# A change to a kernel

A Trainium2 kernel in Tile. Each change is traced through the code before it is run; then its result is given, and at the end why.

## The inputs

From the reference program:

~~~python
D_MODEL = 1024
BATCH = 1
SEQ = 2048
DEPTH = 2
DEC_BATCH = 8
DEC_SEQ = 8
PAST_LEN = 16384
PAGE_SIZE = 128
N_MIXERS = 2
N_LAYERS_A = (DEPTH + N_MIXERS - 1) // N_MIXERS
N_LAYERS_B = DEPTH // N_MIXERS
A_HEADS = 8
A_DK = 128
A_DV = 128
A_QK = A_HEADS * A_DK
A_VW = A_HEADS * A_DV
A_CONV_CH = 2 * A_QK + A_VW
CONV_W = 4
A_PROJ = A_CONV_CH + A_VW + 2 * A_HEADS
B_HEADS = 4
B_DK = 256
B_DV = 512
B_QK = B_HEADS * B_DK
B_VW = B_HEADS * B_DV
B_PROJ = 2 * B_QK + 2 * B_VW
CHUNK = 64
ROPE_BASE = 10000.0
EPS = 1e-6
F32 = jnp.float32
kernel_name = 'hybrid_gdn_retention_step'
_drawn_inputs = setup_inputs
def setup_inputs(seed: int = 0) -> dict:
    key = jax.random.key(seed)
    ks = jax.random.split(key, 16)
    nrm = jax.random.normal
    dt = jnp.exp(jax.random.uniform(ks[8], (N_LAYERS_A, A_HEADS), F32,
                                    math.log(1e-3), math.log(1e-1)))
    return {
        'x_prompt': nrm(ks[0], (BATCH, SEQ, D_MODEL), F32),
        'x_sample': nrm(ks[1], (DEC_BATCH, DEC_SEQ, D_MODEL), F32),
        'state_gdn_ssm': 0.1 * nrm(ks[2], (N_LAYERS_A, DEC_BATCH, A_HEADS, A_DK, A_DV), F32),
        'state_gdn_conv': nrm(ks[3], (N_LAYERS_A, DEC_BATCH, CONV_W - 1, A_CONV_CH), F32),
        'state_ret': 0.1 * nrm(ks[4], (N_LAYERS_B, DEC_BATCH, B_HEADS, B_DK, B_DV), F32),
        'norm_w': 1.0 + 0.02 * nrm(ks[5], (DEPTH, D_MODEL), F32),
        'w_in_a': nrm(ks[6], (N_LAYERS_A, D_MODEL, A_PROJ), F32) * D_MODEL ** -0.5,
        'conv_w_a': nrm(ks[7], (N_LAYERS_A, CONV_W, A_CONV_CH), F32) * CONV_W ** -0.5,
        'a_log_a': jnp.log(jax.random.uniform(ks[9], (N_LAYERS_A, A_HEADS), F32, 1.0, 16.0)),
        'dt_bias_a': dt + jnp.log(-jnp.expm1(-dt)),
        'onorm_a': 1.0 + 0.02 * nrm(ks[10], (N_LAYERS_A, A_DV), F32),
        'w_out_a': nrm(ks[11], (N_LAYERS_A, A_VW, D_MODEL), F32) * A_VW ** -0.5,
        'w_in_b': nrm(ks[12], (N_LAYERS_B, D_MODEL, B_PROJ), F32) * D_MODEL ** -0.5,
        'onorm_b': 1.0 + 0.02 * nrm(ks[13], (N_LAYERS_B, B_HEADS, B_DV), F32),
        'w_out_b': nrm(ks[14], (N_LAYERS_B, B_VW, D_MODEL), F32) * B_VW ** -0.5,
        'final_norm_w': 1.0 + 0.02 * nrm(ks[15], (D_MODEL,), F32),
    }
def setup_inputs(seed=0):
    import zlib
    import numpy as np
    out = dict(_drawn_inputs(seed))
    spreads = {}
    factors = {'onorm_a': 3.314, 'onorm_b': 6.04, 'final_norm_w': 2.848}
    for name, (base, spread) in spreads.items():
        noise = np.random.default_rng([zlib.crc32(name.encode()), seed]).standard_normal(out[name].shape)
        drawn = base * np.exp(spread * noise) if base else spread * noise
        out[name] = __import__('jax').numpy.asarray(drawn.astype(out[name].dtype))
    for name, factor in factors.items():
        out[name] = (out[name] * factor).astype(out[name].dtype)
    return out
~~~

## The kernel

This version passes the check below. Parts that the changes do not touch are left out, as marked.

~~~python
import math
from contextlib import ExitStack, contextmanager
import numpy as np
import concourse.bass as bass
import concourse.tile as tile
from concourse import mybir
from concourse._compat import with_exitstack
F32 = mybir.dt.float32
F32R = mybir.dt.float32r
AF = mybir.ActivationFunctionType
ALU = mybir.AluOpType
SEQ = 2048
D = 1024
NS = 64
AH = 8
BH = 4
EPS = 1e-6
TB = 512
PAST = 16384.0
_OUTS = lambda S: [
    ("yT", (D, S + NS)),
    ("ssm_p", (AH, 128, 128)),
# ... lines 23 to 29 left out
    def __init__(self, tc):
        self.tc = tc
        self.t = 0.0
        self.tasks = []
    def add(self, gen, prio, deps=(), lat=0.0, hp=0):
        k = _Task(gen, prio, [d for d in deps if d is not None and not d.done], self.t + lat, hp)
        self.tasks.append(k)
        return k
    def _runnable(self):
        return [k for k in self.tasks if all(d.done for d in k.deps)]
    def _step(self, k):
        try:
            if k.hp:
                with self.tc.high_priority(offset=k.hp):
                    k.ready = self.t + next(k.gen)
            else:
                k.ready = self.t + next(k.gen)
        except StopIteration:
            k.done = True
            self.tasks.remove(k)
    def pump(self):
        while True:
            c = [k for k in self._runnable() if k.ready <= self.t]
            if not c:
                return
            self._step(min(c, key=lambda k: (k.prio, k.ready)))
    def wait(self, *ks):
        for k in ks:
            while k is not None and not k.done:
                self.pump()
                if not k.done:
                    self.t = max(self.t, min(x.ready for x in self._runnable()))
    def drain(self):
        while self.tasks:
            self.wait(self.tasks[0])
class _Layer:
    pb = None
class _Task:
    def __init__(self, gen, prio, deps, ready, hp):
        self.gen, self.prio, self.deps, self.ready, self.hp, self.done = gen, prio, deps, ready, hp, False
@with_exitstack
def tile_hybrid(ctx: ExitStack, tc: tile.TileContext, a: dict, S: int):
    nc = tc.nc
    V, ACT, PL = nc.vector, nc.scalar, nc.gpsimd
    NB = S // TB
    SBO = 2
    XC = TB + NS
    pipe = _Pipe(tc)
    def mm(out, lhsT, rhs, start=True, stop=True):
        ins = nc.tensor.matmul(out, lhsT, rhs, start=start, stop=stop)
        n = rhs.free_size()
        pipe.t += (max(0.455 * n, 107.0) if rhs.dtype == F32R else max(1.667 * n, 110.0)) / 1000.0
        if PIN:
            tc.keep_in_program_order(ins)
        return ins
    def tr(out, x):
        p = x.shape[0]
        ins = nc.tensor.transpose(out, x, ident[:p, :p])
        pipe.t += 0.11
        if PIN:
            tc.keep_in_program_order(ins)
    cst = ctx.enter_context(tc.tile_pool(name="cst", bufs=1))
    sb = ctx.enter_context(tc.tile_pool(name="sb", bufs=1))
    dr = ctx.enter_context(tc.tile_pool(name="dr", bufs=1, space=bass.MemoryType.DRAM))
    ab = ctx.enter_context(tc.tile_pool(name="ab", bufs=1))
    ps = ctx.enter_context(tc.tile_pool(name="ps", bufs=1, space=bass.MemoryType.PSUM))
    def pp(name):
        return ps.tile([128, 512], F32, tag="pp", bufs=3, name=name)
    def pf(name):
        return ps.tile([128, 512], F32, tag="f", bufs=2, name=name)
    def pc(name):
        return ps.tile([128, 512], F32, tag="c", bufs=1, name=name)
    def po(name):
        return ps.tile([128, 512], F32, tag="o", bufs=2, name=name)
    def until(task):
        while task is not None and not task.done:
            yield 0.3
    v3 = lambda t, b: t.rearrange("p (a b) -> p a b", b=b)
    blk = lambda t: t.rearrange("p (g s) -> p g s", s=32)[:, :, 0:8]
    oct_ = lambda t: t.rearrange("p (g s) -> p g s", s=8)
    x1p_d = dr.tile([D, S + NS], F32, name="x1p_d")
    x1_d = dr.tile([D, S + NS], F32, name="x1_d")
    x2_d = dr.tile([D, S + NS], F32, name="x2_d")
    sr_d = dr.tile([BH, 128, 1024], F32, name="sr_d")
    wh_d = [dr.tile([24, 128, 1024], F32, name=f"wh_d{h}") for h in range(BH)]
    def const(name, shape, src, pool=cst):
        t = pool.tile(list(shape), F32, name=name)
        nc.sync.dma_start(t, src)
        return t
    mhalf = cst.tile([128, 8], F32, name="mhalf")
    phalf = cst.tile([128, 8], F32, name="phalf")
    PL.memset(mhalf, -0.5)
    ACT.activation(phalf, mhalf, AF.Copy, scale=-1.0)
    pre0 = []
    for k in range(2):
        t = ab.tile([128, 4, XC], F32, tag=f"OG{k}", name=f"x0{k}")
        for j in range(4):
# ... lines 127 to 130 left out
            pre0.append(t[:, j, :])
            if k == 0 and j == 0:
                ones = const("ones", (128, 128), a["masks"][:, 1, :])
    ident = const("ident", (128, 128), a["masks"][:, 0, :])
    nw = const("nw", (128, 2, 8), a["norm_w"])
    ssB = cst.tile([128, NB, 4], F32, name="ssB")
    ssBs = cst.tile([64, 1], F32, name="ssBs")
    wn, xn_, wp = [0, 2], [0, 3, 0], [None]
    B = _Layer()
    def xst(name, wide=True):
        if not wide and xn_[1] == 6:
            k = xn_[2] % 6
            xn_[2] += 1
            if k >= 3:
                return B.pb.tile([128, TB], F32, tag=f"p{k - 3}", name=name)
        else:
            k = xn_[0] % min(xn_[1], 3 if B.pb else 4)
            xn_[0] += 1
        return (pa if k == 3 else sb).tile([128, XC], F32, tag=f"xst{k}", name=name)
    def wtile():
        k = wn[0] % wn[1]
        wn[0] += 1
        return (wp[0] if k == 2 else sb).tile([128, 2, 1024], F32R, tag=f"w{k}", name="w")
    def wload(src):
        raw = sb.tile([128, 1024], F32, tag="wraw", bufs=2, name="wraw")
        w = wtile()
        nc.sync.dma_start(raw, src)
        ACT.copy(w[:, 0, :], raw)
        V.tensor_tensor(w[:, 1, :], raw, w[:, 0, :].bitcast(F32), op=ALU.subtract)
        return w
    def wload_ba():
        raw = sb.tile([128, 1024], F32, tag="wraw", bufs=2, name="wraw")
        w = wtile()
        r3, w3 = v3(raw[:, :512], 64), v3(w[:, 0, :], 128)
        nc.sync.dma_start(raw[:, :512], a["w_ba"])
        ACT.copy(w3[:, :, :64], r3)
        V.tensor_tensor(w3[:, :, 64:], r3, w3[:, :, :64].bitcast(F32), op=ALU.subtract)
        return w
    def split(hi, lo, x):
        ACT.copy(hi, x)
        V.tensor_tensor(lo, x, hi.bitcast(F32), op=ALU.subtract)
    PASSES = ((0, 0), (0, 1), (1, 0))
    def passes(w, k, ba):
        if ba:
            c = 128 * k
            both, hi = (w[:, 0, c : c + 128], 0, 128), (w[:, 0, c : c + 64], 1, 64)
            return (both, hi) if k == 0 else (hi, both)
        return [(w[:, wl, k * 128 : (k + 1) * 128], xl, 128) for wl, xl in PASSES]
    def proj(wk, xk, nk, width, second=pp):
        ss = [(0, width)] if width <= 512 else [(0, width // 2), (width // 2, width)]
        pst = [pp("pp"), second("pp")][: len(ss)]
        for k in range(nk):
            for i, (wl, xl) in enumerate(PASSES):
                for (s, e), p in zip(ss, pst):
                    mm(p[:, : e - s], wk(k, wl), xk(k, xl)[:, s:e],
                       start=(k == 0 and i == 0), stop=(k == nk - 1 and i == 2))
            if k < nk - 1:
                pipe.pump()
        return [(p, s, e) for (s, e), p in zip(ss, pst)]
    def colproj2(ws, xk, width, ba=False):
        h = width // 2
        if width <= 512:
# ... lines 193 to 204 left out
        return pst
    def colproj(src, xk, width, second=pp):
        w = wload(src)
        return proj(lambda k, wl: w[:, wl, k * 128 : (k + 1) * 128], xk, 8, width, second)
    def pieces(pst, lo, hi):
        out = []
        for p, s, e in pst:
            l, h = max(s, lo), min(e, hi)
            if l < h:
                out.append((p[:, l - s : h - s], l - lo, h - lo))
        return out
    def rstd_of(ms, out, rows, n):
        V.tensor_scalar(ms, ms, 1.0 / D, EPS, op0=ALU.mult, op1=ALU.add)
        PL.tensor_tensor(out, ms, mhalf[:rows, :n], op=ALU.pow)
    def bcast_rstd(r, rs, name):
        rb = sb.tile([128, XC], F32, tag="rb", name=name)
        p = pf("rbp")
        for c in range(4):
            tr(p[:, c * 128 : (c + 1) * 128], r[:, c : c + 1].to_broadcast([128, 128]))
        ACT.copy(rb[:, :TB], p)
        if rs is not None:
            p = pf("rbs")
            tr(p[:, :NS], rs.to_broadcast([64, 128]))
            ACT.copy(rb[:, TB:], p[:, :NS])
        return rb
    def build_xn(src, n, layer, rb, width, pre=None):
        xn = []
        for k in range(8):
# ... lines 233 to 239 left out
            t = sb.tile([128, XC], F32, tag="tmp", bufs=2, name="xt")
            V.scalar_tensor_tensor(t[:, :width], xs[:, :width], nw[:, layer, k : k + 1], rb[:, :width],
                                   op0=ALU.mult, op1=ALU.mult)
            if k % 2 == 0:
                xp = sb.tile([128, 2, 2, XC], F32R, tag=f"xn{k // 2}", name=f"xn{k // 2}")
# ... lines 245 to 251 left out
    pa = sa.enter_context(tc.tile_pool(name="pa", bufs=1))
    dA = ctx.enter_context(tc.tile_pool(name="dA", bufs=2, space=bass.MemoryType.DRAM))
# ... lines 254 to 258 left out
    slot = const("slot", (128, 5), a["slot"], pa)
# ... lines 260 to 266 left out
    tail = pa.tile([128, 24, 3], F32, name="tail")
    PL.memset(tail, 0.0)
    CS = dr.tile([24, 128, NS], F32, name="CS")
    ZS = pa.tile([128, AH, NS], F32, name="ZS")
    Sst = []
    for g in range(4):
        s = pa.tile([128, 2, 128], F32, name=f"Sst{g}")
        Sst.append(s)
    stA = [None, None]
    def stats_A(n, cs):
        if cs[0] == 0:
            stA[0] = sb.tile([128, 8], F32, tag="ss", bufs=2, name="ss")
            stA[1] = sb.tile([128, 8], F32, tag="rr", bufs=2, name="rr")
        ss, rr = stA
        for c in cs:
            xt = sb.tile([128, 1024], F32, tag="wraw", bufs=2, name="xnat")
            r0 = n * TB + c * 128
            nc.sync.dma_start(xt, a["x_nat"][r0 : r0 + 128, :])
            ACT.activation(xt, xt, AF.Square, accum_out=ss[:, c : c + 1])
        if cs[-1] == 3:
            rstd_of(ss[:, 0:4], rr[:, 0:4], 128, 4)
    def stats_0(pre):
        acc = sb.tile([128, XC], F32, tag="rb", name="acc0")
# ... lines 290 to 292 left out
        ss = sb.tile([128, 8], F32, tag="ss", bufs=2, name="ss")
        rr = sb.tile([128, 8], F32, tag="rr", bufs=2, name="rr")
# ... lines 295 to 302 left out
    def gates(ba, nq, samp, out):
        N8 = nq * 8
        def sm(name, keep=False):
            tag = ("s_" if samp and keep else "g_") + name
            return pa.tile([128, 4, 8], F32, tag=tag, bufs=1 if samp or not keep else 2, name=name)[:, :nq, :]
# ... lines 308 to 313 left out
        gt = pa.tile([128, 4, 40], F32, tag="gt", name="gt")[:, :nq, :]
# ... lines 315 to 351 left out
        gr = pa.tile([32, 128], F32, tag="gr", name="gr")
        V.tensor_copy(gr[:N8], gtp[:N8, :128])
        Gd = dA.tile([4, 8, 128], F32, tag="Gds" if samp else "Gd", name="Gd")
# ... lines 355 to 358 left out
    def front_k(x, gt, nq, hsl, samp):
        nh = hsl.stop - hsl.start
        QK = x.QK
        u8 = lambda t: v3(t, nh)
        Gb = ab.tile([128, 8, 128], F32, tag="gd", bufs=2, name="Gb")
        for q in range(nq):
            nc.sync.dma_start(Gb[:, q * nh : (q + 1) * nh, :], gt["Gd"][q, hsl].partition_broadcast(128))
        dec = ab.tile([128, 8, 128], F32, tag="gd", bufs=2, name="dec")
        x.Kd = Kd = pa.tile([128, 8, 128], F32, tag="Kd", bufs=2, name="Kd")
        n2 = pa.tile([128, 8], F32, tag="n2", bufs=2, name="n2")
# ... lines 369 to 378 left out
        rc = pa.tile([128, 8], F32, tag="rc", bufs=2, name="rc")
        V.reciprocal(rc, n2)
        Bv = pa.tile([128, 8], F32, tag="Bv", bufs=2, name="Bv")
        V.tensor_tensor(u8(Bv), gt["beta"][:, :, hsl], u8(rc), op=ALU.mult)
        nk = pa.tile([128, 8], F32, tag="nk", bufs=2, name="nk")
        PL.tensor_tensor(nk, n2, phalf, op=ALU.pow)
        kds = pa.tile([128, 8], F32, tag="kds", bufs=2, name="kds")
        V.tensor_tensor(u8(kds), gt["ks"][:, :, hsl], u8(Bv), op=ALU.mult)
        X = ab.tile([128, 8, 128], F32, tag="X", bufs=2, name="X")
# ... lines 388 to 402 left out
        if samp:
            x.el = pa.tile([128, 8, 4], F32, tag="el", name="el")
            V.tensor_copy(x.el.unsqueeze(3), Gb.rearrange("p u (g s) -> p u g s", s=32)[:, :, :, 7:8])
        x.X, x.dec, x.Gb, x.nk, x.kds = X, dec, Gb, nk, kds
    def front_x(x, samp):
        X = x.X
        sl = dA.tile([4, 8, 32, 32], F32, tag="sl", name="sl")
# ... lines 410 to 412 left out
        LP = ab.tile([128, 32, 32], F32, tag="LP", name="LP")
        VP = pa.tile([128, 32, 8], F32, tag="VP", name="VP")
# ... lines 415 to 418 left out
        for m in range(nst):
            n = nst - m
            ncol = m // 4 + 1
            tm = pa.tile([128, 256], F32, tag="tm", name="tm")
# ... lines 423 to 427 left out
        XP = v3(pa.tile([128, 256], F32, tag="tm", name="XP"), 32)
        ACT.copy(XP, VP.rearrange("p r c -> p c r"))
        sx = dA.tile([32, 8, 4, 32], F32, tag="sx", name="sx")
# ... lines 431 to 439 left out
        VD = pa.tile([128, 8, 64], F32, tag="VD", name="VD")
# ... lines 441 to 469 left out
        p2 = v3(po("p4"), 64)
# ... lines 471 to 473 left out
    def front_q(x):
        QK, dec, Gb, kds = x.QK, x.dec, x.Gb, x.kds
        Am = pa.tile([128, 8, 128], F32, tag="Am", name="Am")
        Kd = x.Kd
        eq = pa.tile([128, 8], F32, tag="eq", bufs=2, name="eq")
# ... lines 479 to 496 left out
    def front_v(x, VTq):
        vn = pa.tile([128, 8, 128], F32, tag="vn", name="vn")
# ... lines 499 to 510 left out
    def post(gen):
        posts.append(pipe.add(gen, 1, [posts[-1]]))
    def gdn_on(o, u0, x):
        ss = pa.tile([128, 2], F32, tag="oss", bufs=2, name="oss")
        on = pa.tile([128, 2, 128], F32, tag="on", bufs=2, name="on")
        for j in range(2):
            ACT.activation(on[:, j, :], o[:, j, :], AF.Square, scale=128.0 ** -0.5, accum_out=ss[:, j : j + 1])
        so = pa.tile([128, 2], F32, tag="so", bufs=2, name="so")
        PL.tensor_tensor(so, ss, x.eq[:, u0 : u0 + 2], op=ALU.add)
        PL.tensor_tensor(so, so, mhalf[:, :2], op=ALU.pow)
        V.tensor_tensor(on, o, so.unsqueeze(2).to_broadcast([128, 2, 128]), op=ALU.mult)
        return on
    def gdn_post(on, fin, z=None):
        yield LAT_O
        yield from until(z)
        oT = v3(pf("oT"), 128)
        for j in range(2):
            tr(oT[:, j, :], on[:, j, :])
        fin(oT)
    def chain(n, g, x, gt, OG):
        eGl = gt["eGl"]
        hsl = slice(2 * g, 2 * g + 2)
        S_ = Sst[g]
        QK, X, Am, Kd, vn = x.QK, x.X, x.Am, x.Kd, x.vn
        for c in range(4):
# ... lines 536 to 541 left out
            else:
                for hh in range(2):
                    mm(ks[:, hh, :], QK[:, u0 + hh, 0, :], S_[:, hh, :])
                cy = pa.tile([128, 2, 128], F32, tag="cy", name="cy")
# ... lines 546 to 556 left out
            y = pa.tile([128, 2, 128], F32, tag="y", name="y")
# ... lines 558 to 569 left out
            def fin(oT, c=c):
                og = pa.tile([128, 2, 128], F32, tag="og", bufs=2, name="og")
                tk = slice(c * 128, (c + 1) * 128)
                V.scalar_tensor_tensor(og, oT[:, 0:2], onA[:, 0:1], x.Z[:, :, tk], op0=ALU.mult, op1=ALU.mult)
                split(OG[:, :, 0, tk], OG[:, :, 1, tk], og)
# ... lines 575 to 579 left out
    def sample_cs(ct):
        cs = pa.tile([128, 4, NS], F32, tag="cp", bufs=2, name="cs")
        nc.sync.dma_start(cs, CS[ct : ct + 4].rearrange("c p t -> p c t"))
        return cs
    def sample_qkv(s, x):
        QK = ring(x).rearrange("p a b c -> p (a b c)")[:, :2048].rearrange("p (u t d) -> p u t d", u=8, t=2)
        PL.memset(QK, 0.0)
        for t in range(2):
            cs = sample_cs(8 * (1 - t) + 4 * s)
            for u in range(8):
                tok = slice(32 * (u // 4), 32 * (u // 4) + 32)
                PL.tensor_copy(blk(QK[:, u, t, :]), oct_(cs[:, u % 4, tok]))
        x.QK = QK
    def sample_v(s, q):
        VT = pa.tile([128, TB], F32, tag="acc", bufs=2, name="VTs")
        VT = v3(VT, 128)
        PL.memset(VT, 0.0)
        cs = sample_cs(16 + 4 * s)
        for u in range(4):
            PL.tensor_copy(blk(VT[:, u, :]), oct_(cs[:, u, 32 * q : 32 * q + 32]))
        return lambda u: VT[:, u, :]
    def chain_s(s, x):
        QK, X, Am, Kd, vn = x.QK, x.X, x.Am, x.Kd, x.vn
        for up in range(4):
# ... lines 604 to 624 left out
            cy = pa.tile([128, 2, 128], F32, tag="cy", name="cy")
# ... lines 626 to 632 left out
            y = pa.tile([128, 2, 128], F32, tag="y", name="y")
# ... lines 634 to 639 left out
            for j in range(2):
                st = S4[j]
                ye = pa.tile([128, TB], F32, tag="acc", bufs=2, name="ye")
# ... lines 643 to 651 left out
            def fin(oT, u0=u0, tok=tok):
                for j in range(2):
                    h = 4 * s + (u0 + j) % 4
                    V.scalar_tensor_tensor(oct_(ZS[:, h, tok]), blk(oT[:, j, :]), onA[:, 0:1],
                                           oct_(ZS[:, h, tok]), op0=ALU.mult, op1=ALU.mult)
            post(gdn_post(on, fin))
    def conv_tile(pst, ct, dst, samp):
        acc = pa.tile([128, TB], F32, tag="acc", bufs=2, name="acc")
# ... lines 660 to 671 left out
        p = pa.tile([128, 3 + TB], F32, tag="cp", bufs=2, name="cp")
# ... lines 673 to 680 left out
        if samp:
            (ap, _, _), = pieces(pst, TB, XC)
            q = pa.tile([128, 8, 11], F32, tag="cps", name="cps")
# ... lines 684 to 686 left out
            as_ = pa.tile([128, 8, 8], F32, tag="as", bufs=2, name="as_")
# ... lines 688 to 693 left out
    def outproj_A(n, r, OG):
        width = XC if n == SBO else TB
        acc = sb.tile([128, XC], F32, tag="rb", name="ssacc") if r == 1 else None
# ... lines 697 to 722 left out
    def sqsum(acc, x, k):
        if k == 0:
            ACT.activation(acc, x, AF.Square)
        else:
            t = sb.tile([128, XC], F32, tag="tmp", bufs=2, name="sqt")
            t = t[:, : acc.shape[1]]
            ACT.activation(t, x, AF.Square)
            V.tensor_tensor(acc, acc, t, op=ALU.add)
    def colsum(acc, n, samp):
        p = pf("csum")
        for c in range(4):
            mm(p[:, c : c + 1], acc[:, c * 128 : (c + 1) * 128], ones[:, 0:1])
        V.tensor_copy(ssB[:, n, :], p[:, 0:4])
        if samp:
            mm(p[:64, 4:5], acc[:, TB:XC], ones[:, 0:1])
            V.tensor_copy(ssBs, p[:64, 4:5])
        yield 0.0
# ... lines 740 to 743 left out
    def add_front(x, gt, nq, hsl, samp):
        x.fk = pipe.add(front_k(x, gt, nq, hsl, samp), 3, [x.g, last["fq"]], LAT_E, hp=HP_K)
        x.fx = pipe.add(front_x(x, samp), 2, [x.fk, last["fx"]], hp=HP_X)
        last["fx"] = x.fx
    def add_fq(x):
        x.fq = pipe.add(front_q(x), 4, [x.fk, last["ch"]], LAT_E, hp=HP_Q)
        last["fq"] = x.fq
    zprev = [None]
    slots = [None] * 3
    head = [0]
    def flush_A(keep):
        while len(pend) > keep:
            pn, pr, pair = pend.pop(0)
            for x in pair:
                pipe.wait(x.ch)
                pipe.wait(x.lp)
            outproj_A(pn, pr, [x.OG for x in pair])
            for x in pair:
                x.free = True
    def ring(x):
# ... lines 764 to 771 left out
        slots[k] = x
        x.free = False
        pool = pa if k == 2 else ab
        return pool.tile([128, 2, 2, XC], F32 if x.samp else F32R, tag=f"OG{k}", name=f"OG{k}")
    def z_proj(x, samp):
# ... lines 777 to 780 left out
        x.Z = pa.tile([128, 2, TB], F32, tag="Z", name="Z")
# ... lines 782 to 791 left out
    for n in range(NB):
# ... lines 793 to 801 left out
        ba = sb.tile([128, XC], F32, tag="tmp", bufs=2, name="ba")
# ... lines 803 to 806 left out
        if samp:
            bas = pa.tile([128, 256], F32, tag="tm", name="bas").rearrange("p (q g s) -> p q g s", q=2, s=32)[:104]
# ... lines 809 to 813 left out
        for g in range(4):
# ... lines 815 to 823 left out
            x.QK = ab.tile([128, 8, 2, 128], F32, tag="QK", bufs=2, name="QK")
# ... lines 825 to 840 left out
            VT = pa.tile([128, 2, TB], F32, tag="VT", name="VT")
# ... lines 842 to 872 left out
    def finish_A():
        wn[:], xn_[:2] = [0, 2], [0, 2]
        flush_A(0)
        pipe.drain()
        nc.sync.dma_start(a["conv_p"].rearrange("c p j -> p c j"), tail)
        sa.close()
    gam = a["gam"]
    def open_B():
        finish_A()
        pb = ctx.enter_context(tc.tile_pool(name="pb", bufs=1))
        B.pb = wp[0] = pb
        wn[1] = 3
        B.rsc = const("rsc", (128, 4, 3), a["rsc"], pb)
        B.kms = const("kms", (128, 4, 5), a["kms"], pb)
    onB = const("onB", (128, 4, 4), a["onorm_b"])
    def rope(pair, c, sn, outs, lo, hi, v=lambda t: t):
        for (p0, s, e), (p1, _, _) in zip(pieces(pair[0], lo, hi), pieces(pair[1], lo, hi)):
            rope_to(p0, p1, c[:, s:e], sn[:, s:e], [out(s, e) for out in outs], v)
    def rope_to(p0, p1, c, sn, outs, v=lambda t: t):
        n = c.shape[1]
        for out, (f0, f1), op in ((outs[0], (c, sn), ALU.subtract), (outs[1], (sn, c), ALU.add)):
            t = [sb.tile([128, XC], F32, tag="tmp", bufs=2, name="rt")[:, :n] for _ in range(2)]
            V.tensor_tensor(t[0], p0, f0, op=ALU.mult)
            V.tensor_tensor(t[1], p1, f1, op=ALU.mult)
            V.tensor_tensor(out, v(t[0]), v(t[1]), op=op)
    def rope_in(x, c, sn):
        t = [sb.tile([128, XC], F32, tag="tmp", bufs=2, name="rt")[:, :TB] for _ in range(2)]
        V.tensor_tensor(t[0], x[:, 0], c, op=ALU.mult)
        V.tensor_tensor(t[1], x[:, 1], sn, op=ALU.mult)
        V.tensor_tensor(x[:, 0], x[:, 0], sn, op=ALU.mult)
        V.tensor_tensor(x[:, 1], x[:, 1], c, op=ALU.mult)
        V.tensor_tensor(x[:, 1], x[:, 1], x[:, 0], op=ALU.add)
        V.tensor_tensor(x[:, 0], t[0], t[1], op=ALU.subtract)
    def quads(h):
        qkg = lambda t: [a["w_qkg"][t + i] for i in range(2)]
        out = [(qkg(16 + 4 * h), False), (qkg(18 + 4 * h), False), (qkg(2 * h), False), (qkg(8 + 2 * h), False)]
        return out + [([a["w_v"][h, kp + 2 * i] for i in range(2)], True) for kp in range(2)]
    def quarters(src, vkind):
        if vkind:
            q = [[v3(src[j], 512)[:, :, 256 * i : 256 * i + 256] for i in range(2)] for j in range(2)]
            return q[0][0], q[1][0], q[0][1], q[1][1]
        return [src[j][:, 512 * i : 512 * i + 512] for j in range(2) for i in range(2)]
    def halves_of(src, vkind, u):
        if vkind:
            return [src[j][:, 512 * u + 256 * i : 512 * u + 256 * i + 256] for i in range(2) for j in range(2)]
        return [src[j][:, 512 * i + 256 * u : 512 * i + 256 * u + 256] for j in range(2) for i in range(2)]
    @contextmanager
    def behind():
        traced = nc.cur_bb.bb.instructions
        with ExitStack() as st:
            for e in (ACT, V):
                st.enter_context(tc.issue_after(next(i for i in reversed(traced) if i.engine == e.engine)))
            yield
    def prep(u):
        pb = B.pb
        tag = ("ta", "tb")[u]
        for h, t in ((h, t) for h in range(BH) for t in range(6)):
            src, vkind = quads(h)[t]
            R = pb.tile([128, 4, 256], F32R, tag=tag, bufs=2, name="Rw")
            Sm = pb.tile([128, 4, 256], F32, tag=tag, bufs=2, name="Sm")
            A11, A12, A21, A22 = (R[:, i, :].bitcast(F32) for i in range(4))
            for x, y in zip((A11, A12, A21, A22), halves_of(src, vkind, u)):
                nc.sync.dma_start(x, y)
            yield 10.0
            PL.tensor_tensor(Sm[:, 0], A21, A22, op=ALU.add)
            PL.tensor_tensor(Sm[:, 1], Sm[:, 0], A11, op=ALU.subtract)
            PL.tensor_tensor(Sm[:, 2], A11, A21, op=ALU.subtract)
            PL.tensor_tensor(Sm[:, 3], A12, Sm[:, 1], op=ALU.subtract)
            yield 10.0
            with behind():
                ACT.copy(R, Sm)
                V.tensor_tensor(Sm.bitcast(F32R), Sm, R.bitcast(F32), op=ALU.subtract)
            yield 8.0
            out = wh_d[h][4 * t : 4 * t + 4].rearrange("x p (l v c) -> p x l v c", l=2, v=2)[:, :, :, u, :]
            nc.sync.dma_start(out[:, :, 0], R.bitcast(F32))
            nc.sync.dma_start(out[:, :, 1], Sm)
            yield 8.0
    def wstream(h):
# ... lines 951 to 955 left out
        for i in range(0, len(jobs), 2):
            w, raw = wtile(), None
            for j, (t, x) in enumerate(jobs[i : i + 2]):
                o = w[:, j, :]
                src, vkind = q[t]
                if x < 4:
                    if raw is None:
                        raw = sb.tile([128, 1024], F32, tag="wraw", bufs=2, name="wraw")
                    d = raw[:, 512 * j : 512 * j + 512]
                    nc.sync.dma_start(v3(d, 256) if vkind else d, quarters(src, vkind)[x])
                    split(o[:, :512], o[:, 512:], d)
                else:
                    nc.sync.dma_start(o.bitcast(F32), wh_d[h][4 * t + x - 4])
            for j in range(2):
                yield v3(w[:, j, :], 512)
    def build_halves(n, rb):
        pb = B.pb
        xs_, ts = [None] * 8, [None] * 8
        xn = [None] * 8
        for p in range(4):
            xp = [sb.tile([128, 2, 2, XC], F32R, tag=f"xn{p}", name=f"xn{p}")]
            for j in range(2):
                xn[2 * p + j] = xp[0][:, j]
        T2, T3, N4 = ([pb.tile([128, 2, 2, 256], F32R, tag=t, bufs=2, name=t) for _ in range(2)]
                      for t in ("ta", "tb", "tc"))
        T2, T3, N4 = ([t[kt // 2][:, kt % 2] for kt in range(4)] for t in (T2, T3, N4))
        l, r = slice(0, 256), slice(256, 512)
        for kt in range(4):
            xs, t = [], []
            for k in (kt, kt + 4):
                x = xst("xs")
                nc.sync.dma_start(x[:, :TB], x1_d[k * 128 : (k + 1) * 128, n * TB : (n + 1) * TB])
                y = sb.tile([128, XC], F32, tag="tmp", bufs=2, name="xt")
                V.scalar_tensor_tensor(y[:, :TB], x[:, :TB], nw[:, 1, k : k + 1], rb[:, :TB],
                                       op0=ALU.mult, op1=ALU.mult)
                xs.append(x)
                t.append(y)
            lo_, hi_ = xn[kt], xn[kt + 4]
            split(lo_[:, 0, l], lo_[:, 1, l], t[0][:, l])
            split(hi_[:, 0, :TB], hi_[:, 1, :TB], t[1][:, :TB])
            V.tensor_tensor(xs[0][:, l], t[0][:, r], t[0][:, l], op=ALU.subtract)
            V.tensor_tensor(xs[0][:, r], t[1][:, r], xs[0][:, l], op=ALU.subtract)
            V.tensor_tensor(xs[1][:, l], t[1][:, r], t[0][:, r], op=ALU.subtract)
            V.tensor_tensor(xs[1][:, r], t[1][:, l], xs[0][:, r], op=ALU.subtract)
            split(lo_[:, 0, r], lo_[:, 1, r], xs[0][:, l])
            split(T2[kt][:, 0], T2[kt][:, 1], xs[0][:, r])
            split(T3[kt][:, 0], T3[kt][:, 1], xs[1][:, l])
            split(N4[kt][:, 0], N4[kt][:, 1], xs[1][:, r])
        return dict(
            b11=lambda kt, xl: xn[kt][:, xl, l], t1=lambda kt, xl: xn[kt][:, xl, r],
            b21=lambda kt, xl: xn[kt + 4][:, xl, l], b22=lambda kt, xl: xn[kt + 4][:, xl, r],
            t2=lambda kt, xl: T2[kt][:, xl], t3=lambda kt, xl: T3[kt][:, xl], n4=lambda kt, xl: N4[kt][:, xl])
    def seven(product, c):
        add = lambda e, out, x, y: e.tensor_tensor(out, x, y, op=ALU.add)
        ACT.copy(c[0][0], product("b11"))
        ACT.copy(c[1][1], product("t1"))
        add(V, c[0][1], product("t2"), c[0][0])
        add(V, c[0][0], product("b21"), c[0][0])
        add(V, c[1][0], product("t3"), c[0][1])
        add(PL, c[0][1], c[0][1], c[1][1])
        add(PL, c[1][1], c[1][0], c[1][1])
        add(V, c[0][1], product("b22"), c[0][1])
        add(V, c[1][0], product("n4"), c[1][0])
    def quad(ws, xo, out):
        def product(x):
            w, bank = next(ws), pp("sq")[:, :256]
            for kt in range(4):
                for i, (wl, xl) in enumerate(PASSES):
                    mm(bank, w[:, wl, kt * 128 : (kt + 1) * 128], xo[x](kt, xl),
                       start=(kt == 0 and i == 0), stop=(kt == 3 and i == 2))
                if kt % 2:
                    pipe.pump()
            return bank
        seven(product, [[out[:, i, 256 * j : 256 * j + 256] for j in range(2)] for i in range(2)])
    def vquad(ws, xo, Vt):
        def product(x):
            ww, bank = [next(ws), next(ws)], pp("sv")
            for kt in range(4):
                w = ww[kt // 2]
                for i, (wl, xl) in enumerate(PASSES):
                    for c in range(2):
                        mm(bank[:, c * 256 : (c + 1) * 256], xo[x](kt, xl)[:, c * 128 : (c + 1) * 128],
                           w[:, wl, (kt % 2) * 256 : (kt % 2 + 1) * 256],
                           start=(kt == 0 and i == 0 and c == 0), stop=(kt == 3 and i == 2 and c == 1))
                pipe.pump()
            return v3(bank, 256)
        seven(product, [[Vt[:, 2 * j : 2 * j + 2, 256 * i : 256 * i + 256] for j in range(2)] for i in range(2)])
    def ret_on(o, h, col):
        pb = B.pb
        ss = pb.tile([128, 1], F32, tag="oss", bufs=2, name="oss")
        on = pb.tile([128, 512], F32, tag="on", name="on")
        ACT.activation(on, o, AF.Square, scale=512.0 ** -0.5, accum_out=ss)
        so = pb.tile([128, 1], F32, tag="so", bufs=2, name="so")
        PL.tensor_tensor(so, ss, B.rsc[:, h, col : col + 1], op=ALU.add)
        PL.tensor_tensor(so, so, mhalf[:, :1], op=ALU.pow)
        ACT.activation(on, o, AF.Copy, scale=so)
        return on
    def ret_post(on, fin):
        yield LAT_O
        oT = v3(pf("oT"), 128)
        for d in range(4):
            tr(oT[:, d, :], on[:, d * 128 : (d + 1) * 128])
        fin(oT)
    def ret_prompt(n, h, QR, KR, Vt, GT, OG, S_):
        pb = B.pb
        gC = float(gam[h] ** 128)
        rmask = pb.tile([128, 128], F32, tag="rmk", bufs=2, name="rmk")
        nc.sync.dma_start(rmask, a["rmask"][:, h, :])
        for c in range(4):
            tk = slice(c * 128, (c + 1) * 128)
            first = n == 0 and c == 0
            kT = pf("kT")
            for k in range(2):
                tr(kT[:, k * 128 : (k + 1) * 128], KR[:, k, tk])
            Kt = pb.tile([128, 2, 256], F32R, tag="Kt", name="Kt")
            ACT.activation(Kt[:, 0, :], kT[:, :256], AF.Copy, scale=B.rsc[:, h, 1:2])
            V.scalar_tensor_tensor(Kt[:, 1, :], kT[:, :256], B.rsc[:, h, 1:2], Kt[:, 0, :].bitcast(F32),
                                   op0=ALU.mult, op1=ALU.subtract)
            ap = pc("ap")[:, :128]
            for k in range(2):
                mm(ap, KR[:, k, tk], QR[:, k, tk], start=(k == 0), stop=(k == 1))
            A = pb.tile([128, 128], F32, tag="A", name="A")
            Ah = pb.tile([128, 2, 128], F32R, tag="Ah", name="Ah")
            V.tensor_tensor(A, ap, rmask, op=ALU.mult)
            split(Ah[:, 0], Ah[:, 1], A)
            if not first:
                Qc = pb.tile([128, 2, 2, 128], F32R, tag="Qc", name="Qc")
                split(Qc[:, 0], Qc[:, 1], QR[:, :, tk])
                Sc = [pb.tile([128, 2, 512], F32R, tag=t, name="Sc") for t in ("Vsh", "st")]
                for k in range(2):
                    split(Sc[k][:, 0], Sc[k][:, 1], S_[:, k])
            Vh = pb.tile([128, 2, 512], F32R, tag="Vh", name="Vh")
            split(Vh[:, 0], Vh[:, 1], Vt[:, c])
            yield LAT_R
            o = po("o")
            if not first:
                for k in range(2):
                    for i, (ql, sl) in enumerate(PASSES):
                        mm(o, Qc[:, ql, k], Sc[k][:, sl], start=(k == 0 and i == 0), stop=False)
            for i, (al, vl) in enumerate(PASSES):
                mm(o, Ah[:, al], Vh[:, vl], start=(first and i == 0), stop=(i == 2))
            yield from until(posts[-1])
            on = ret_on(o, h, 0)
            for k in range(2):
                p = po("p") if k == 0 else pf("p")
                for i, (al, vl) in enumerate(PASSES):
                    mm(p, Kt[:, al, k * 128 : (k + 1) * 128], Vh[:, vl], start=(i == 0), stop=(i == 2))
                if first:
                    V.tensor_copy(S_[:, k], p)
                else:
                    V.scalar_tensor_tensor(S_[:, k], S_[:, k], gC, p, op0=ALU.mult, op1=ALU.add)
            def fin(oT, tk=tk):
                og = sb.tile([128, XC], F32, tag="tmp", bufs=2, name="og")
                og = v3(og[:, :TB], 128)
                V.tensor_tensor(og, oT, GT[:, :, tk], op=ALU.mult)
                for d in range(2):
                    split(OG[d][:, :, 0, tk], OG[d][:, :, 1, tk], og[:, 2 * d : 2 * d + 2, :])
            post(ret_post(on, fin))
            yield 1.0
        if n == NB - 1:
            nc.sync.dma_start(a["ret_p"][h].rearrange("(k p) v -> p k v", p=128), S_)
        else:
            nc.sync.dma_start(sr_d[h], S_.rearrange("p k v -> p (k v)"))
    def ret_sample(h, QRs, KRs, vraw, GTs, OG):
        pb = B.pb
# ... lines 1121 to 1124 left out
        V3 = pb.tile([128, 2, 512], F32R, tag="Vsh", name="V3")
        r3s = pb.tile([128, 2, 512], F32, tag="st", name="r3")
# ... lines 1127 to 1140 left out
        As = sb.tile([128, XC], F32, tag="tmp", bufs=2, name="As")[:, :256]
        V.tensor_tensor(As, ap, rms, op=ALU.mult)
        Ash = pb.tile([128, 256], F32R, tag="Ah", name="Ash")
        ACT.copy(Ash, As)
        V.tensor_tensor(Ash[64:128], As[64:128], Ash[64:128].bitcast(F32), op=ALU.subtract)
        K3 = pb.tile([128, 2, 256], F32R, tag="p2", name="K3")
        kd = B.kms[:, h, 4:5]
        ACT.activation(K3, v3(kT, 256), AF.Copy, scale=kd)
# ... lines 1149 to 1152 left out
        def load(i):
# ... lines 1154 to 1156 left out
            if j < 2 or h < 3:
                if j % 2 == 0:
                    tag, bufs = ("st", 1) if j < 2 else ("tc", 2)
                    st2[0] = pb.tile([128, 2, 512], F32, tag=tag, bufs=bufs, name="st")
# ... lines 1161 to 1169 left out
        for half in range(2):
            o = po("os")
            mm(o, Ash[:, half * 128 : (half + 1) * 128], V3[:, half], start=True, stop=False)
            for k in range(2):
                yield LAT_ST
                i0 = 8 * half + 4 * k
                t = pipe.t
                def query(b4):
                    r = slice(32 * b4, 32 * b4 + 32)
                    return mm(o[r], QRs[:, k, half * 128 + 32 * b4 : half * 128 + 32 * b4 + 32], loads[i0 + b4],
                              start=False, stop=(k == 1))
                last_in = query(3)
                with tc.issue_after(last_in.ins):
# ... lines 1183 to 1185 left out
                for b4 in range(4):
                    i = i0 + b4
                    st = loads[i]
                    Kt = pb.tile([128, 128], F32R, tag=("Kt", "Qc")[b4 % 2], name="Kts")
# ... lines 1190 to 1200 left out
            def fin(oT, half=half):
                og = pb.tile([128, 4, 32], F32, tag="ogs", name="ogs")
                V.tensor_tensor(og.rearrange("p d (g t) -> p d g t", t=8),
                                oT.rearrange("p d (g s) -> p d g s", s=32)[:, :, :, 0:8],
                                GTs[:, :, 32 * half : 32 * half + 32].rearrange("p d (g t) -> p d g t", t=8),
                                op=ALU.mult)
                cs = slice(TB + 32 * half, TB + 32 * half + 32)
                for d in range(2):
                    split(OG[d][:, :, 0, cs], OG[d][:, :, 1, cs], og[:, 2 * d : 2 * d + 2, :])
            post(ret_post(on, fin))
    def outproj_B(n, h, OG, width, acc):
        src = x1_d if h == 0 else x2_d
        for cp in range(4):
            w = wload(a["w_out_b"][h, cp])
            for ci in range(2):
# ... lines 1216 to 1219 left out
                xs = xst("xr", width > TB)
                nc.sync.dma_start(xs[:, :TB], src[rows, n * TB : (n + 1) * TB])
                if width > TB:
                    nc.sync.dma_start(xs[:, TB:], src[rows, S : S + NS])
                for p, s, e in pst:
                    V.tensor_tensor(xs[:, s:e], xs[:, s:e], p[:, : e - s], op=ALU.add)
                nc.sync.dma_start(x2_d[rows, n * TB : (n + 1) * TB], xs[:, :TB])
                if width > TB:
                    nc.sync.dma_start(x2_d[rows, S : S + NS], xs[:, TB:])
                if acc is not None:
                    sqsum(acc[:, :width], xs[:, :width], ct)
                pipe.pump()
    def final(n, acc, samp):
        p = pf("csum")
        ss = sb.tile([128, 8], F32, tag="ss", bufs=2, name="ss")
        rr = sb.tile([128, 8], F32, tag="rr", bufs=2, name="rr")
# ... lines 1236 to 1257 left out
    def ret_rb(n):
        ss = sb.tile([128, 8], F32, tag="ss", bufs=2, name="ss")
        rr = sb.tile([128, 8], F32, tag="rr", bufs=2, name="rr")
        V.tensor_copy(ss[:, 0:4], ssB[:, n, :])
        rstd_of(ss[:, 0:4], rr[:, 0:4], 128, 4)
        if n:
            return bcast_rstd(rr, None, "rbB")
        V.tensor_copy(ss[:64, 4:5], ssBs)
        rstd_of(ss[:64, 4:5], rr[:64, 4:5], 64, 1)
        return bcast_rstd(rr, rr[:64, 4:5], "rbB")
    pendB = []
    css = cst.tile([128, 2, NS], F32, name="css")
# ... lines 1270 to 1273 left out
    def flush_B():
        (pn, ph, pOG, pw, ptask) = pendB.pop(0)
        pipe.wait(ptask)
        pipe.wait(posts[-1])
        acc = sb.tile([128, XC], F32, tag="rb", name="facc") if ph == 3 else None
        outproj_B(pn, ph, pOG, pw, acc)
        if ph == 3:
            pipe.add(final(pn, acc, pn == 0), 2, lat=2.0)
    def rows_of(kind):
        return [(lambda s, e, j=j: (QRs[:, j].rearrange("p (b s) -> p b s", s=32)[:, :, 0:8] if kind == 0 else
                                    KRs[:, j].rearrange("p (a r t) -> p a r t", r=4, t=32))) for j in range(2)]
# ... lines 1285 to 1288 left out
    for n in range(NB):
        for h in range(4):
# ... lines 1291 to 1296 left out
            GT = ab.tile([128, 4, TB], F32, tag="QK", bufs=2, name="GT")
            if start:
                xn_[:2] = [0, 2]
                stash = sb.tile([128, XC], F32, tag="xst2", name="stash")
                GTs = v3(stash[:, :256], NS)
                raws = stash[:, 256:512].rearrange("p (k j t) -> p k j t", k=2, j=2)
            elif samp:
                GTs = pb.tile([128, 4, NS], F32, tag="GTs", bufs=2, name="GTs")
                raws = pb.tile([128, 2, 2, NS], F32, tag="raws", name="raws")
            if n:
                S_ = pb.tile([128, 2, 512], F32, tag="Sr", bufs=2, name="Sr")
# ... lines 1308 to 1330 left out
            for kind in range(2):
# ... lines 1332 to 1340 left out
                if h == 0 and kind == 0:
                    cs = ab.tile([128, 2, TB], F32, tag="LP", name="cs")
                    nc.sync.dma_start(cs, a["rope"][:, :, n * TB : (n + 1) * TB])
                dst = ab.tile([128, 2, TB], F32, tag=("X", "gd")[kind], bufs=2, name=("QR", "KR")[kind])
                if kind == 0:
                    QR = dst
                else:
                    KR = dst
# ... lines 1349 to 1357 left out
            if start:
                open_B()
                pb = B.pb
                Gs, GTs = GTs, pb.tile([128, 4, NS], F32, tag="GTs", bufs=2, name="GTs")
# ... lines 1362 to 1368 left out
            if samp:
                pipe.wait(posts[-1])
                QRs = pb.tile([128, 2, 256], F32, tag="p0", name="QRs")
                KRs = pb.tile([128, 2, 256], F32, tag="p1", name="KRs")
# ... lines 1373 to 1377 left out
            Vt = pb.tile([128, 4, 512], F32, tag="Vt", name="Vt")
            if n >= FIRST7:
                vquad(ws, xo, Vt)
            else:
                if n == 0:
                    S_ = pb.tile([128, 2, 512], F32, tag="Sr", bufs=2, name="Sr")
                pv = [pp("pv"), pp("pv"), pp("pv"), po("pv")]
                pvs = po("pvs") if samp else None
                for kp in range(4):
                    w = wload(a["w_v"][h, kp])
                    for kk in range(2):
# ... lines 1389 to 1393 left out
                        for c, i in order:
                            xl, wl = PASSES[i]
                            mm(pv[c], xn[k][:, xl, c * 128 : (c + 1) * 128], w[:, wl, wk],
                               start=(k == 0 and i == 0), stop=(k == 7 and i == 2))
                        for i, (xl, wl) in enumerate(PASSES if samp else ()):
                            mm(pvs[:64], xn[k][:, xl, TB:XC], w[:, wl, wk],
                               start=(k == 0 and i == 0), stop=(k == 7 and i == 2))
                        pipe.pump()
                for c in range(4):
                    ACT.copy(Vt[:, c], pv[c])
                if samp:
                    vraw = pb.tile([128, 512], F32, tag="p2", name="vraw")[:64]
                    ACT.copy(vraw, pvs[:64])
            if h == 3 and n + 1 < NB:
                if n + 1 < FIRST7:
                    xn = build_xn(x1_d, n + 1, 1, rb, TB)
                else:
                    pipe.wait(*ptask)
                    xo = build_halves(n + 1, rb)
            end = n == NB - 1 and h == 3
            if pendB and not end:
                flush_B()
            if end:
                OG = [sb.tile([128, 2, 2, XC], F32R, tag=f"xn{k}", name=f"OG{k}") for k in range(2)]
            else:
                OG = [ab.tile([128, 2, 2, XC], F32R, tag=f"OG{k}", name=f"OG{k}") for k in range(2)]
# ... lines 1420 to 1426 left out
PIN = False
FIRST7 = 2
LAT_E = 4.0
LAT_SUB = 51.0
LAT_K = 5.5
LAT_T = 0.8
LAT_Q = 0.7
LAT_SUBS = 20.0
LAT_M = 1.8
LAT_C = 2.0
LAT_O = 4.3
HP_C = 0
HP_X = 0
HP_Q = 0
HP_K = 0
LAT_ST = 2.0
LAT_R = 4.2
def _consts(S):
    i = np.arange(128)
    f = np.float32
    same = (i[:, None] // 32) == (i[None, :] // 32)
# ... lines 1448 to 1456 left out
    slot = np.zeros((128, 5), f)
# ... lines 1458 to 1465 left out
    gam = np.exp(lg)
    rmask = np.zeros((128, 4, 128), f)
    rsc = np.zeros((128, 4, 3), f)
    kms = np.zeros((128, 4, 5), f)
# ... lines 1470 to 1486 left out
    pos = np.concatenate([np.arange(S, dtype=f), np.tile(f(PAST) + np.arange(8, dtype=f), 8)])
# ... lines 1488 to 1490 left out
def kernel(**inputs):
    import concourse.bacc as _bacc
    from concourse.bass_utils import run_bass_kernel_spmd as _run
    S = SEQ
# ... lines 1495 to 1527 left out
    for k, v in arrays.items():
        v = np.ascontiguousarray(v)
        feed["in_" + k] = v
        aps[k] = nc.dram_tensor("in_" + k, v.shape, mybir.dt.from_np(v.dtype), kind="ExternalInput").ap()
    for k, shape in _OUTS(S):
        aps[k] = nc.dram_tensor("out_" + k, shape, F32, kind="ExternalOutput").ap()
# ... lines 1534 to 1550 left out
~~~

## The check

Each version is built for the chip and then run in the instruction-level simulator with its race detector on. The run must end, and the outputs must be finite and agree with the reference within bounds. A version can fail by a data race, a semaphore race, a deadlock, NaN or inf, wrong values, a read of memory that it has not written, or a refusal by the build. The simulator fills memory that was never written with NaN and refuses most reads of bytes that still belong to an earlier tile. Tile gives a tile its slot at its first write; tiles of one tag take their slots in the order in which the code first writes them, while other ready work may be reordered; a deadlock over slots is found when the kernel is built.

## Change 1, to the kernel above

~~~diff
--- before.py
+++ after.py
@@ -111,7 +111,7 @@
     x1_d = dr.tile([D, S + NS], F32, name="x1_d")
     x2_d = dr.tile([D, S + NS], F32, name="x2_d")
     sr_d = dr.tile([BH, 128, 1024], F32, name="sr_d")
-    wh_d = [dr.tile([24, 128, 1024], F32, name=f"wh_d{h}") for h in range(BH)]
+    wh_d = [dr.tile([8, 128, 1024], F32, name=f"wh_d{h}") for h in range(BH)]
     def const(name, shape, src, pool=cst):
         t = pool.tile(list(shape), F32, name=name)
         nc.sync.dma_start(t, src)
@@ -926,7 +926,7 @@
     def prep(u):
         pb = B.pb
         tag = ("ta", "tb")[u]
-        for h, t in ((h, t) for h in range(BH) for t in range(6)):
+        for h, t in ((h, t) for h in range(BH) for t in (4, 5)):
             src, vkind = quads(h)[t]
             R = pb.tile([128, 4, 256], F32R, tag=tag, bufs=2, name="Rw")
             Sm = pb.tile([128, 4, 256], F32, tag=tag, bufs=2, name="Sm")
@@ -943,7 +943,7 @@
                 ACT.copy(R, Sm)
                 V.tensor_tensor(Sm.bitcast(F32R), Sm, R.bitcast(F32), op=ALU.subtract)
             yield 8.0
-            out = wh_d[h][4 * t : 4 * t + 4].rearrange("x p (l v c) -> p x l v c", l=2, v=2)[:, :, :, u, :]
+            out = wh_d[h][4 * t - 16 : 4 * t - 12].rearrange("x p (l v c) -> p x l v c", l=2, v=2)[:, :, :, u, :]
             nc.sync.dma_start(out[:, :, 0], R.bitcast(F32))
             nc.sync.dma_start(out[:, :, 1], Sm)
             yield 8.0
@@ -953,19 +953,37 @@
         for ts in ([0], [1], [2], [3], [4, 5]):
             for x in (0, 4, 5, 1, 6, 7, 3):
                 jobs += [(t, x) for t in ts]
+        live = {}
+        def ready(t):
+            r = [sb.tile([128, 1024], F32, tag="wraw", bufs=2, name="wraw") for _ in range(2)]
+            for x, y in zip(r, q[t][0]):
+                nc.sync.dma_start(x, y)
+            P = ab.tile([128, 2, 512], F32, tag="LP", name="LP")
+            A11, A12, A21, A22 = quarters(r, False)
+            PL.tensor_tensor(P[:, 0], A21, A22, op=ALU.add)
+            PL.tensor_tensor(P[:, 1], P[:, 0], A11, op=ALU.subtract)
+            PL.tensor_tensor(A21, A11, A21, op=ALU.subtract)
+            live[t] = {0: A11, 4: P[:, 0], 5: P[:, 1], 1: A12, 6: A21, 7: P[:, 0], 3: A22}
+        ready(0)
         for i in range(0, len(jobs), 2):
             w, raw = wtile(), None
             for j, (t, x) in enumerate(jobs[i : i + 2]):
                 o = w[:, j, :]
                 src, vkind = q[t]
-                if x < 4:
+                if not vkind:
+                    split(o[:, :512], o[:, 512:], live[t][x])
+                    if x == 4:
+                        PL.tensor_tensor(live[t][7], live[t][1], live[t][5], op=ALU.subtract)
+                    if x == 3 and t < 3:
+                        ready(t + 1)
+                elif x < 4:
                     if raw is None:
                         raw = sb.tile([128, 1024], F32, tag="wraw", bufs=2, name="wraw")
                     d = raw[:, 512 * j : 512 * j + 512]
-                    nc.sync.dma_start(v3(d, 256) if vkind else d, quarters(src, vkind)[x])
+                    nc.sync.dma_start(v3(d, 256), quarters(src, True)[x])
                     split(o[:, :512], o[:, 512:], d)
                 else:
-                    nc.sync.dma_start(o.bitcast(F32), wh_d[h][4 * t + x - 4])
+                    nc.sync.dma_start(o.bitcast(F32), wh_d[h][4 * t - 16 + x - 4])
             for j in range(2):
                 yield v3(w[:, j, :], 512)
     def build_halves(n, rb):
@@ -1425,7 +1443,7 @@
         flush_B()
     pipe.drain()
 PIN = False
-FIRST7 = 2
+FIRST7 = 1
 LAT_E = 4.0
 LAT_SUB = 51.0
 LAT_K = 5.5
~~~

### Trace

1. The diff, in order.
   - `wh_d` shrinks from `[24, 128, 1024]` to `[8, 128, 1024]` for each of four heads (DRAM).
   - `prep` runs t over (4, 5) in place of 0 to 5. Its tiles, under tags "ta" and "tb", are unchanged.
   - The store index becomes `4 * t - 16 : 4 * t - 12`.
   - `wstream` gains `live` and `ready(t)`: two "wraw" tiles (bufs=2, sb), one `P` of `[128, 2, 512]` F32 under `ab` tag "LP", and three GpSimd operations. `ready(0)` is called before the loop.
   - Non-vkind jobs split from `live[t][x]`. x == 4 adds a GpSimd subtract, and x == 3 with t < 3 calls `ready(t + 1)`.
   - The vkind branch loads as before, and its half-sum load uses the index `4 * t - 16 + x - 4`.
   - `FIRST7` goes from 2 to 1, so n = 1 also takes the seven-product path.

2. DRAM indices. For t = 4 the store covers rows 0:4, and for t = 5 rows 4:8. The loads for x = 4, 5, 6, 7 give 0 to 3 at t = 4 and 4 to 7 at t = 5. Everything stays inside 8 rows, and each row read has a matching store. `pipe.wait(*ptask)` stands before `build_halves(n + 1, rb)`. With FIRST7 = 1 that is reached at n = 0, h = 3, so the stores are traced before the first load. The two halves u = 0 and 1 fill disjoint columns. This place closes.

3. Arithmetic of `ready`. `prep` had Sm0 = A21+A22, Sm1 = Sm0-A11, Sm2 = A11-A21, Sm3 = A12-Sm1, which were x = 4, 5, 6, 7. The new code has P0 = A21+A22, P1 = P0-A11, then A21 overwritten by A11-A21 after its only other reader, and P0 overwritten by A12-P1. The last comes after the split for x = 4. The job order is 0, 4, 5, 1, 6, 7, 3, so x = 7 reads P0 after the rewrite. The values agree. The operands are F32 in SBUF with equal start partitions and no PSUM operand, so GpSimd may take them.

4. The "wraw" ring. Does the second pair of raws meet live readers of the first? At job 6 (t = 0, x = 3), `split(..., live[0][3])` is written first and `ready(1)` follows. All readers of the old raws therefore precede the new first write, and the dependence runs forward. The last set, t = 3, is finished at job 27, before `raw` is taken for job 28. Whether a left-out line loads through "wraw" between quads cannot be seen. On the printed lines this ring closes.

5. Job numbering. `jobs` holds t = 0 at 0..6, t = 1 at 7..13, t = 2 at 14..20, t = 3 at 21..27 and the value jobs at 28..55. The loop handles pairs (0,1), (2,3) and so on, and yields only after both of a pair are written. `ready(1)` comes in pair (6,7), `ready(2)` in pair (12,13), `ready(3)` in pair (20,21). Each `quad` draws seven items by `next(ws)`. `GT` is `[128, 4, TB]` and a quad fills two of its tiles, so two quads use items 0..13. The Q quad uses 14..20 and the K quad 21..27. Item 20, the seventh product of Q, forces pair (20,21), so `ready(3)` is traced inside the Q quad.

6. Who else uses "LP" in `ab`, a pool opened with `bufs=1`? Layer A's `LP = ab.tile([128, 32, 32], F32, tag="LP", ...)` is drained by `finish_A` before the seven path. In layer B the loop over kinds has:
   `if h == 0 and kind == 0:` / `cs = ab.tile([128, 2, TB], F32, tag="LP", name="cs")` / `nc.sync.dma_start(cs, a["rope"]...)`.
   The table is written once per n and the name stays bound for both kinds and all four heads. The size is the same 4096 bytes, so space does not grow. The question is lifetime: one slot, two kinds of tenant.

7. Trip n = 1, h = 0, the first seven-path block. P for t = 0, 1 and 2 takes the slot in turn during the gate quads, with readers ending before the next first write. At kind = 0 `cs` is first written, after P(2)'s first write. Its DMA waits for P(2)'s last reader. P(2) is read by the splits of jobs 15 (x = 4), 16 (x = 5) and 19 (x = 7) and by the GpSimd subtract at x = 4, all traced after the `cs` load. Do those readers need `cs`? They need only P, the raws and a `wtile` slot, freed by matmuls of earlier products. P(2) can drain and `cs` can load. No cycle yet.

8. Next tenant. `dst`, the output of the Q quad, is allocated after the `cs` block, so the Q quad runs after the `cs` load, and its item 20 calls `ready(3)`. There `PL.tensor_tensor(P[:, 0], A21, A22, op=ALU.add)` is P(3)'s first write. With one slot, and first writes kept in code order, it must wait until `cs` is released, which means after every access of `cs`.

9. Accesses of `cs` still to come: the rotation of Q, then of K at h = 0, then of both kinds at h = 1, 2 and 3. The calls sit in left-out lines (1349 to 1357). The guard `h == 0 and kind == 0` makes this the only printed load for the whole n, and `rope_in(x, c, sn)` takes full-TB tables. K's rotation at h = 0 works in place on the K quad's result.

10. The K quad's items 22 and 23 are x = 4 and 5 of t = 3, made by `split(o[:, :512], o[:, 512:], live[3][4])` and `live[3][5]`, which are P(3)[:, 0] and P(3)[:, 1]. The circle is: P(3)'s first write waits for the release of `cs`; that release waits for K's rotation; the rotation waits for the K quad; the K quad's matmuls wait for the splits; the splits read P(3).

11. Can a reordering break it? Every link is a data dependence or the slot itself, so moving other ready work ahead does not help. A second circle stands behind it: at h = 1 P(0) to P(3) want the same slot while the rotations of heads 1 to 3 still read `cs`. In the earlier code nothing in `wstream` used "LP", so `cs` could keep the slot for all of n.

12. Could this show as a race or stale data instead? Tile holds a first write until the previous tenant's accessors are done, so P does not overwrite `cs`. The outcome is a wait with no end, found when slots are assigned.

13. Weighing. The DRAM indices, half sums and "wraw" order close. The "LP" slot does not: its single buffer holds `cs` across heads while P(3) and all later P tiles need it, P(3) to produce what one of `cs`'s remaining readers consumes. This holds on every schedule from n = 1, h = 0. The exact rotation line is unseen, and the load guard leaves little room there. The forecast is a deadlock over slots at the build.

Verdict before the run: it deadlocks (chance of passing: 5 in 100).

### Result

The version deadlocked.

~~~text
DeadlockException: Deadlock detected!
Tile rmk_25821 (needed by I-25822, InstDMACopy from kernel.py::1081) is waiting for a slot of tag 'rmk' (without tag= or offset=, a tile's tag is its name) of pool 'pb' (bufs=2); all of that tag's slots are held by rmk_23387, rmk_24640.
Tile wraw_22810 (needed by I-22811, InstDMACopy from kernel.py::983) is waiting for a slot of tag 'wraw' (without tag= or offset=, a tile's tag is its name) of pool 'sb' (bufs=2); all of that tag's slots are held by wraw_22525, wraw_22526.
Tile w_22843 (needed by I-22844, InstDMACopy from kernel.py::986) is waiting for a slot of tag 'w2' of pool 'pb' (bufs=1); all of that tag's slots are held by w_22664.
Tile LP_22529 (needed by I-22530, InstTensorTensor from kernel.py::963) is waiting for a slot of tag 'LP' (without tag= or offset=, a tile's tag is its name) of pool 'ab' (bufs=1); all of that tag's slots are held by cs_22371.
Tile Sr_24603 (needed by I-24604, InstDMACopy from kernel.py::1326) is waiting for a slot of tag 'Sr' (without tag= or offset=, a tile's tag is its name) of pool 'pb' (bufs=2); all of that tag's slots are held by Sr_21822, Sr_23350.
Tile Qc_23681 (needed by I-23682, InstTensorCopy from kernel.py::170) is waiting for a slot of tag 'Qc' (without tag= or offset=, a tile's tag is its name) of pool 'pb' (bufs=1); all of that tag's slots are held by Qc_23519.
Tile xr_23183 (needed by I-23184, InstDMACopy from kernel.py::1239) is waiting for a slot of tag 'xst2' of pool 'sb' (bufs=1); all of that tag's slots are held by xr_23072.
Tile xr_23224 (needed by I-23225, InstDMACopy from kernel.py::1239) is waiting for a slot of tag 'xst0' of pool 'sb' (bufs=1); all of that tag's slots are held by xr_23106.
Tile xr_23260 (needed by I-23261, InstDMACopy from kernel.py::1239) is waiting for a slot of tag 'xst1' of pool 'sb' (bufs=1); all of that tag's slots are held by xr_23147.
[cut]
~~~

## Trying a fix

Steps 8 to 10 found it: LP_22529, first written at line 963, waits for cs_22371 in the one slot of 'LP'. The held wraw and 'w2' slots follow. `ready` must keep its sums off that slot; its four raw quarters can hold them, with no new tile.

~~~diff
--- before.py
+++ after.py
@@ -959,10 +959,6 @@
             for x, y in zip(r, q[t][0]):
                 nc.sync.dma_start(x, y)
-            P = ab.tile([128, 2, 512], F32, tag="LP", name="LP")
             A11, A12, A21, A22 = quarters(r, False)
-            PL.tensor_tensor(P[:, 0], A21, A22, op=ALU.add)
-            PL.tensor_tensor(P[:, 1], P[:, 0], A11, op=ALU.subtract)
-            PL.tensor_tensor(A21, A11, A21, op=ALU.subtract)
-            live[t] = {0: A11, 4: P[:, 0], 5: P[:, 1], 1: A12, 6: A21, 7: P[:, 0], 3: A22}
+            live[t] = {0: A11, 4: A21, 5: A21, 1: A12, 6: A11, 7: A21, 3: A22}
         ready(0)
         for i in range(0, len(jobs), 2):
@@ -973,5 +969,10 @@
                 if not vkind:
                     split(o[:, :512], o[:, 512:], live[t][x])
+                    if x == 0:
+                        PL.tensor_tensor(live[t][6], live[t][0], live[t][4], op=ALU.subtract)
+                        PL.tensor_tensor(live[t][4], live[t][4], live[t][3], op=ALU.add)
                     if x == 4:
+                        PL.tensor_tensor(live[t][5], live[t][3], live[t][6], op=ALU.subtract)
+                    if x == 5:
                         PL.tensor_tensor(live[t][7], live[t][1], live[t][5], op=ALU.subtract)
                     if x == 3 and t < 3:
~~~

Nothing in `wstream` then takes 'LP', so `cs` may live through all heads. After x == 0, A11 becomes A11-A21 and A21 becomes A21+A22; after x == 4 the latter becomes A22-(A11-A21), after x == 5 A12 minus that. Each split precedes its overwrite. Space falls or stays equal. The risks are a slightly different rounding, `FIRST7` = 1 against the bounds, and slots in left-out lines that the cut message may hide; a pass is likelier. Chance of passing: 77 in 100.

The patched version passed the check.

The pass confirms that taking P off "LP" ends the circle; the patched version was not run on a chip. It cures the fault and keeps the whole change. It gives up an overlap: the first two sums now wait for the x == 0 split and the third for the x == 4 split, and x == 5's value is summed in another order. Its two hunks were tested together, neither alone. A tag of P's own would also break the circle, if 4096 bytes per partition are free.

## Why change 1 failed

The deciding rule is Tile's: a slot is freed only after all accesses of its holder, and a tag's first writes keep the order of the code. Before the change `wstream` took nothing from "LP". No weight product of layer B then needed that slot, and `cs`, loaded once per n, could keep it for all four heads.

On a chip. The build stops while the instructions are being ordered, so no program exists and nothing reaches a chip.

The trace in hindsight. Steps 8 to 10 decided it, and they hold: `ready(3)` falls inside the Q quad, where its P meets the slot of `cs`.

Step 5 is false at "the value jobs at 28..55": two t values times seven x values give 14 jobs, so 28..41, 42 in all. The finding does not use that number.

Step 9 rested on left-out rotation lines; the result, with `cs` still holding the slot, supports it. The second circle at h = 1 in step 11 was not run separately; the patched version removes it too, since it has no P. The failing build stopped before any values, so it tested the values of neither step 2 nor step 3. The patched version keeps step 2's indices and passed with them, but it writes the sums of step 3 to other places and forms the one for x == 5 in another order.

To carry over. When a weight or operand generator starts to take a tile from a tag that other tiles use, list that tag's other tenants and their last readers. Then check, wherever those tenants can hold all of the tag's buffers, whether the release of a buffer needs a product that the new tile feeds.
